# A change to a kernel

A Trainium2 kernel in raw Bass. Each change is traced through the code before it is run; then its result is given, and at the end why.

## The inputs

From the reference program:

~~~python
D_MODEL = 1024
BATCH = 1
SEQ = 256
DEPTH = 2
N_A = DEPTH // 2
N_B = DEPTH - N_A
HEAD_DIM = 64
CHUNK = 128
N_SG = 12
SG_WIDTH = N_SG * HEAD_DIM
DIL_PAIRS = ((128, 1), (512, 4), (2048, 16))
HEADS_PER_DIL = 4
N_DIL_HEADS = HEADS_PER_DIL * len(DIL_PAIRS)
DIL_Q_WIDTH = N_DIL_HEADS * HEAD_DIM
DIL_OUT_WIDTH = HEADS_PER_DIL * HEAD_DIM
N_MEM = 256
MEM_HEADS = 4
MEM_WIDTH = MEM_HEADS * HEAD_DIM
N_EXPERTS = 16
N_EXPERT_GROUPS = 4
EXPERTS_PER_GROUP = N_EXPERTS // N_EXPERT_GROUPS
TOP_K = 2
D_EXPERT = 1024
MOE_BLOCK = 128
ALPHA = (2 * DEPTH) ** 0.25
BETA = (8 * DEPTH) ** -0.25
LN_EPS = 1e-5
ATT_SCALE = 1.0 / math.sqrt(HEAD_DIM)
DEPTH_2 = 1
GRID_W = 64
MEM_LEN = 256
N_BRANCHES = 3
RET_HEADS = 4
RET_QK_DIM = 128
RET_V_DIM = 256
RET_CHUNK = 128
ROPE_BASE = 10000.0
NA_HEADS = 8
NA_HEAD_DIM = 64
NA_ROWS = 8
NA_COLS = 16
XA_HEADS = 4
XA_HEAD_DIM = 128
MOE_GROUPS = 4
MOE_EXPERTS_PER_GROUP = 4
MOE_TOP_K = 2
MOE_D_FF = 512
RMS_EPS = 1e-6
GN_EPS = 1e-5
def setup_inputs(seed=0):
    out = dict(first_inputs(seed))
    for name, value in second_inputs(seed + 1).items():
        if name != "x":
            out[name + "_2"] = value
    return out
def setup_inputs(seed=0):
    import zlib
    import numpy as np
    out = dict(_drawn_inputs(seed))
    spreads = {}
    factors = {'sg_ln_g': 8.0,
     'sg_ln_b': 2.734,
     'ret_norm_gain_2': 37.502,
     'na_rpb_2': 21.359,
     'g_mem_2': 8.0,
     'b_router_expert_2': 64.0,
     'g_final_2': 8.733,
     'g_ffn_2': 6.824,
     'b_router_group_2': 7.82}
    for name, (base, spread) in spreads.items():
        noise = np.random.default_rng([zlib.crc32(name.encode()), seed]).standard_normal(out[name].shape)
        drawn = base * np.exp(spread * noise) if base else spread * noise
        out[name] = jnp.asarray(drawn.astype(out[name].dtype))
    for name, factor in factors.items():
        out[name] = (out[name] * factor).astype(out[name].dtype)
    return out
~~~

## The kernel

This version passes the check below. Parts that the changes do not touch are left out, as marked.

~~~python
import math
import numpy as np
import concourse.bass as bass
from concourse import mybir
from concourse.alu_op_type import AluOpType as ALU
F32 = mybir.dt.float32
I32 = mybir.dt.int32
ACT = mybir.ActivationFunctionType
AX = mybir.AxisListType
P = 128
T, D = 256, 1024
TC, DC = T // P, D // P
DEPTH = 2
ALPHA = (2 * DEPTH) ** 0.25
LN_EPS, GN_EPS, RMS_EPS = 1e-5, 1e-5, 1e-6
HD = 64
# ... lines 17 to 20 left out
DIL_HEADS = 4
N_EXP, N_GRP, PER_GRP = 16, 4, 4
RET_HEADS, RET_QK, RET_V = 4, 128, 256
NA_HEADS, NA_ROWS, NA_COLS, GRID_W = 8, 8, 16, 64
XA_HEADS = 4
BIG = 1e30
RING = 6
# ... lines 28 to 35 left out
C_IDENT, C_FLIP, C_BEFORE, C_ONES, C_IOTA = 0, 128, 256, 384, 512
C_EARLIER, C_NAMASK, C_MHALF, C_ALPHA = 640, 656, 720, 728
C_N = 856
def constants():
# ... lines 40 to 62 left out
    half = RET_QK // 2
# ... lines 64 to 66 left out
    return {
        "const": c,
        "dist": np.ascontiguousarray(dist.astype(np.float32)),
        "later": np.ascontiguousarray(np.concatenate([fwd, bwd] + rope, 1).astype(np.float32)),
    }
SLOPES = [float(np.float32(2.0) ** np.float32(-8.0 * k / 12)) for k in range(1, 13)]
W_N = 15616
L0 = dict(memN=8960, memT=0, sgw=4096, swT=5632, u=7424, gv=8960, qmT=10496, oT=2048, p=11008, pT=12032, bs=14336)
# ... lines 75 to 81 stand in the diff
NA = dict(qT=3072, kT=6144, v=2048, gate=4096, p=11264, oT=7168, pT=0)
RET = dict(q=0, k=1024, qT=2048, kT=3072, v=4096, rg=6144, D=8192, sd=10240, tmp=11264, y=0, yT=4096, gate=2048)
W_AB, W_ROPE = 14336, 15360
# ... lines 85 to 89 left out
MOE = dict(h=0, silu=512, y=1024, hT=1536, pick=2048, pickg=2304, pickT=2560, acc=4224)
NORM_ORDER = ["gv", "ln1_0", "ln2_0", "mem", "ln1_1", "ln2_1", "mix", "gn", "ffn", "final"]
NORM_AT = {name: 2 * (n + 1) for n, name in enumerate(NORM_ORDER)}
def build(nc, a, out):
    from contextlib import ExitStack
    with ExitStack() as ctx:
# ... lines 96 to 99 left out
        xT = sb("xT", [P, DC, T])
        xe = xT[:].rearrange("p c t -> p (c t)").rearrange("p (b c s) -> p b c s", b=2, c=DC)
        mkv = sb("mkv", [P, DEPTH, 2, 512])
        prm = sb("prm", [P, 2, 2, D])
        con = sb("con", [P, C_N])
# ... lines 105 to 110 stand in the diff
        br2 = sb("br2", [P, TC, 20])
        dec = sb("dec", [P, 8])
        stats = sb("stats", [P, 8, 6])
        mv8 = sb("mv8", [P, 8, 2])
        var8 = sb("var8", [P, 8])
        rstd = sb("rstd", [P, 8])
# ... lines 117 to 129 left out
        psum_all = ctx.enter_context(nc.psum_tensor("psum", [P, 8, 512], F32))
        psum = [psum_all[:, i, :] for i in range(8)]
        RB = {"v": psum[0:4], "a": psum[4:8]}
        sems = {}
        def S(name):
            if name not in sems:
                sems[name] = ctx.enter_context(nc.semaphore(name))
            return sems[name]
        def W(at, *shape):
            n = int(np.prod(shape))
            ap = work[:, at:at + n]
            if len(shape) == 1:
                return ap
            names = "abc"[:len(shape)]
            return ap.rearrange(f"p ({' '.join(names)}) -> p {' '.join(names)}", **dict(zip(names, shape)))
        ident = con[:, C_IDENT:C_IDENT + P]
        flip = con[:, C_FLIP:C_FLIP + P]
        before = con[:, C_BEFORE:C_BEFORE + P]
# ... lines 148 to 181 left out
        class Attention:
# ... lines 183 to 201 left out
            def tiles(self, n):
# ... lines 203 to 209 left out
            def out(self, n):
                return self.out0 + n // 2 + 1
        att_0 = Attention(MEM_HEADS, HD, [L0["p"], L0["p"] + 512], [L0["pT"] + 512 * k for k in range(4)])
        att_m = Attention(MEM_HEADS, HD, L1_MEM["p"], L1_MEM["pT"])
        att_d = Attention(DIL_HEADS, HD, L1_DIL["p"], L1_DIL["pT"], order=(1, 0), sources=3)
        att_x = Attention(XA_HEADS, P, [XA["p"], XA["p"] + 512], [XA["pT"] + 512 * k for k in range(4)])
        att_n = Attention(NA_HEADS, HD, [NA["p"], NA["p"] + 512], [NA["pT"] + 512 * k for k in range(4)])
        def plus(a, b):
            return a + b if not isinstance(a, int) else b + a
        class Pass:
# ... lines 220 to 247 left out
            def sem(self, name):
                return S(("more_" if self.more else "moe_") + name)
# ... lines 250 to 263 left out
            def there(self, i, B):
                return self.sem("piece%d" % self.place[i]), plus(16 * (i // RAW + 1), B["piece"]) if self.more else self.landed[i]
# ... lines 266 to 291 left out
        def _(pe):
# ... lines 293 to 295 left out
            def bank(r, product=None, by=None):
                j = taken[r]
                taken[r] += 1
                if j >= BANKS:
                    pe.wait_ge(*emptied[r][j - BANKS])
                if by is None:
                    key = product + "_" + r
                    made[key] = made.get(key, 0) + 1
                    by = (S(key), made[key])
                emptied[r].append(by)
                return RB[r][j % BANKS]
            def full(r, ins):
                ins.then_inc(S(r + "_full"), 1)
                return (S(r + "_full"), taken[r])
            def wait_made(product):
                for r in "va":
                    if product + "_" + r in made:
                        pe.wait_ge(S(product + "_" + r), made[product + "_" + r])
# ... lines 314 to 321 stand in the diff
                        pe.wait_ge(S(loaded[t]), 16)
                    if norm is not None:
# ... lines 324 to 332 stand in the diff
                    ins = pe.matmul(b[:, cols_at[0]:cols_at[1]], lhsT=lhsT(c), rhs=rhs(c), start=(c == 0), stop=(c == k - 1))
                return ins
            def nat(w, act, k, n, r, product, pack=False):
                if not pack:
                    for t in range(TC):
                        done = tile(w, act, k, n, t, r, product)
                    return done
                b = bank(r, product)
# ... lines 341 to 350 left out
            def two_turned(w, act, k, j, r, product):
                b = bank(r, product)
                for cc in range(2):
                    f = (2 * j + cc) * P
                    ins = gemm(b, (cc * T, (cc + 1) * T), lambda c: w[:, c, f:f + P], lambda c: act[:, c, :], k)
                return full(r, ins)
            def as_cols(n, at=0, width=512):
                return chunk(n)[:, at:at + 8 * width].rearrange("p (c n) -> p c n", c=8)
            def as_rows(n):
                return chunk(n).rearrange("p (c n) -> p c n", c=4)
            def scores(A, n, q, keys, bias=None):
                t, heads = A.pairs[n]
                width = A.width(n)
                for first in range(0, A.sources, A.together(n)):
                    banks = []
# ... lines 366 to 388 left out
            def values(A, n, v):
                pe.wait_ge(S("att_pT_a"), max(A.upto[n], A.upto[n + 1]))
                b = bank("v", by=(S("att_o"), A.out(n)))
                for m in (n, n + 1):
                    t, heads = A.pairs[m]
                    pT, tiles = A.pT(m), A.tiles(m)
# ... lines 395 to 429 left out
            def keep(k, last):
                acc = W(MOE["acc"], TC, 2, 512)
# ... lines 432 to 440 left out
            def experts(ph, p, first, end, closing=False):
                sem, B = ph.sem, ph.base(p)
                g_bank, u_bank, y_bank, m_bank = psum[4:8]
                h, y, hT = W(MOE["h"], 512), W(MOE["y"], 512), W(MOE["hT"], 4, 2, CAP)
                pick, pickg, pickT = W(MOE["pick"], TC, P), W(MOE["pickg"], TC, P), W(MOE["pickT"], TC, P)
                F = ph.cols
                halves = range(DC // 2), range(DC // 2, DC)
                def gather(g, half, to):
                    pe.wait_ge(sem("pick"), plus(4 * (g + 1), B["pick"]))
                    for c in range(4):
                        at = (4 * half + c) * P
                        for t in range(TC):
                            ins = pe.matmul(to[:, c * P:(c + 1) * P], lhsT=x[:, t, at:at + P], rhs=pick[:, t, :],
                                            start=(t == 0), stop=(t == TC - 1))
                    ins.then_inc(sem("gathered"), 1)
                def piece(matrix, e, q):
                    i = ph.at(matrix, e, q)
                    pe.wait_ge(*ph.there(i, B))
# ... lines 459 to 463 left out
                def up(matrix, to, e, chunks):
                    per = PIECE // ph.width
                    for c in chunks:
                        q, b = divmod(c, per)
                        if b == 0:
                            piece(matrix, e, q)
                        w = ph.room(ph.at(matrix, e, q))[:, b * ph.width:(b + 1) * ph.width]
                        lhsT = xe[:, e // 2 % 2, c, e % 2 * CAP:(e % 2 + 1) * CAP]
                        ins = in_halves(to, F, lhsT, w, c == 0, c == DC - 1)
                        if b == per - 1:
                            ins.then_inc(sem("used"), 1)
                def down(e):
                    for c in range(2 * F // P):
# ... lines 477 to 479 left out
                        if b == 2 and ph.at("down", e, q) == ph.pieces - 1 and not ph.more:
                            pe.wait_ge(sem("tail"), 16 + B["tail"])
# ... lines 482 to 485 left out
                def scatter(e):
                    pe.wait_ge(sem("y"), plus(e + 1, B["y"]))
                    pe.wait_ge(sem("pickT"), plus(e + 1, B["pickT"]))
                    for t in range(TC):
                        for half in range(2):
                            rows_h = slice(half * CAP, (half + 1) * CAP)
                            ins = pe.matmul(psum[2 * t + half], lhsT=pickT[rows_h, t, :], rhs=y[rows_h, :],
                                            start=(e == 0 and not ph.more), stop=(e == N_EXP - 1 and closing))
                            if e == N_EXP - 1 and closing:
                                ins.then_inc(sem("scattered"), 1)
                def turn_h(e):
                    pe.wait_ge(sem("h"), plus(e + 1, B["h"]))
                    for c in range(F // P):
                        ins = pe.transpose(y_bank[:, c * P:(c + 1) * P], h[:, c * P:(c + 1) * P], ident)
# ... lines 500 to 532 stand in the diff
                    down(e)
                if end == N_EXP:
                    scatter(N_EXP - 1)
            def expert_layer(k):
# ... lines 537 to 540 left out
                early = N_EXP - LAST[k]
# ... lines 542 to 566 left out
            wait_made("memT")
            memT = W(L0["memT"], DC, T)
# ... lines 569 to 577 left out
            def mem_parts(qT, l):
                mk = mkv[:, l, 0, :].rearrange("p (c m) -> p c m", c=2)
# ... lines 580 to 586 left out
            wait_made("qm")
            wait_made("mkv")
# ... lines 589 to 614 left out
            pe.wait_ge(S("norm"), NORM_AT["gv"])
# ... lines 616 to 625 left out
            pe.wait_ge(S("att_o"), att_0.out(2))
            oT = W(L0["oT"], 2, T)
            pe.wait_ge(S("con_in"), 16)
            freed[n], freed[n + 1] = by_tiles([as_cols(n), as_cols(n + 1)], lambda c: xT[:, c, :] if c < 6 else oT[:, c - 6, :], DC, "z"); n += 2
            turn(x, DC, "xT", "ln1_0", between=lambda: turned(as_cols(n, 0, 256), memT, DC, 2, "a", "mkv"))
            pe.wait_ge(S("wr_in"), 16)
            route(wr, 16, 1, lambda: nat(as_cols(n, 2048, 256), memT, DC, 256, "a", "mkv", pack=True))
# ... lines 633 to 643 stand in the diff
            scores(att_m, 0, q, keys)
            w = as_cols(n)
            two_turned(w, xT, DC, 0, "a", "qkv")
            scores(att_m, 1, q, keys)
            turn_weights(att_m, 0)
            freed[n] = two_turned(w, xT, DC, 1, "a", "qkv"); n += 1
            scores(att_m, 2, q, keys)
            turn_weights(att_m, 1)
            w = as_cols(n)
            two_turned(w, xT, DC, 0, "a", "qkv")
            scores(att_m, 3, q, keys)
            values(att_m, 0, v)
            turn_weights(att_m, 2)
            freed[n] = two_turned(w, xT, DC, 1, "a", "qkv"); n += 1
# ... lines 658 to 663 stand in the diff
                return qT[head(hh), hh // 2, t * P:(t + 1) * P]
            def dil_k(h, g):
                hh = g * DIL_HEADS + h
# ... lines 667 to 680 left out
            scores(att_d, 3, dil_q, dil_k)
            turn_weights(att_d, 2)
            wait_made("qkv")
            values(att_d, 0, dil_v)
            turn_weights(att_d, 3)
            values(att_d, 2, dil_v)
            pe.wait_ge(S("att_o"), att_d.out(2))
# ... lines 688 to 696 stand in the diff
            expert_layer(1)
            n += phases[1].chunks
            freed[n] = nat(as_cols(n), memT, DC, 512, "a", "xa"); n += 1
            turn(W(XA["H"], TC, D), DC, "xT", "mix")
            wait_made("xT")
            freed[n] = turned(as_cols(n), xT, DC, 4, "a", "xa"); n += 1
            wait_made("xa")
            qT, kT, mv2 = W(XA["qT"], 4, T), mk2, W(XA["mv"], TC, 512)
# ... lines 705 to 738 left out
            pe.wait_ge(S("att_o"), att_x.out(2))
# ... lines 740 to 787 left out
            pe.wait_ge(S("att_o"), att_n.out(6))
# ... lines 789 to 831 left out
        def _(act):
            took = [0]
            counted = {}
            def bank():
                took[0] += 1
                act.wait_ge(S("a_full"), took[0])
                return RB["a"][(took[0] - 1) % BANKS]
# ... lines 839 to 842 left out
            def empty(dst, product, func=ACT.Copy, n=512, scale=None):
                b = bank()
                src = b[:, 0:n]
                if len(dst.shape) == 3:
                    src = src.rearrange("p (a b) -> p a b", a=dst.shape[1])
                kw = {} if scale is None else {"scale": scale}
                act.activation(dst, src, func, **kw).then_inc(S(product + "_a"), 1)
            def turn(dst, tiles, product, between=None):
                for job in range(1, tiles // 2, 2):
                    t, j = divmod(job, tiles // 4)
                    if t > 0 and between is not None:
                        between()
                    empty(dst[:, 4 * j:4 * j + 4, t * P:(t + 1) * P], product)
# ... lines 856 to 861 left out
            def weights(A, n):
                for a_ in range(2):
                    I = A.task(n, a_)
                    act.wait_ge(S("att_nm"), I + 1)
                    p = A.p(n)[:, a_, :]
                    src = A.bank[n, a_][:, 0:T] if A.sources == 1 else p
                    act.activation(p, src, ACT.Exp, bias=att_mx[:, I:I + 1], scale=-1.0,
                                   accum_out=att_sum[:, I:I + 1]).then_inc(S("att_p"), 1)
            def turn_weights(A, n):
                if n >= len(A.pT_at):
                    act.wait_ge(S("att_o"), A.out(n - len(A.pT_at)))
# ... lines 873 to 877 left out
            def routed(k):
                act.wait_ge(S("logit_max"), k)
                e, lgt, nm, sm = rt[:, 1, :], rt[:, 0, :], rsm[:, 0, :], rsm[:, 1, :]
                if k < 3:
                    for c in range(TC):
                        act.activation(e[:, c * 16:(c + 1) * 16], lgt[:, c * 16:(c + 1) * 16], ACT.Exp, bias=nm[:, c:c + 1],
                                       accum_out=sm[:, c:c + 1]).then_inc(S("logit_exp"), 1)
                else:
                    act.activation(rt[:, 3, :], rt[:, 2, :], ACT.Exp).then_inc(S("logit_exp"), 1)
                    act.activation(rsm[:, 3, :], rsm[:, 2, :], ACT.Exp).then_inc(S("logit_exp"), 1)
            def experts(ph, p, first, end):
# ... lines 889 to 895 stand in the diff
                def gate(e):
                    act.wait_ge(sem("used"), plus(ph.at("gate", e, ph.nq - 1) + 1, B["used"]))
                    if e > 0:
                        act.wait_ge(sem("h"), plus(e, B["h"]))
                    act.activation(silu[:, 0:F], g_bank[:, 0:F], ACT.Silu).then_inc(sem("silu"), 1)
# ... lines 901 to 914 stand in the diff
                    act.copy(y, y_bank).then_inc(sem("y"), 1)
            def expert_layer(k):
                early = N_EXP - LAST[k]
# ... lines 918 to 920 left out
                with act.If(fills > CAP):
                    experts(phases[k], None, early, N_EXP)
                    extras[k].again(act, experts)
                with act.Else():
# ... lines 925 to 931 stand in the diff
            gv, u = W(L0["gv"], TC, SGW), W(L0["u"], 6, T)
            empty(W(L0["qmT"], 2, T), "qm", scale=-HD ** -0.5)
            empty(gv[:, :, 512:SGW], "gv", ACT.Gelu)
# ... lines 935 to 947 left out
            turn(xT, DC, "xT", between=lambda: empty(mkv[:, 1, 0, :], "mkv"))
            routed(1)
            empty(mkv[:, 1, 1, :], "mkv")
            expert_layer(0)
            turn(xT, DC, "xT")
# ... lines 953 to 958 stand in the diff
            turn_weights(att_m, 0)
            empty(qT[:, 2:4, :], "qkv", scale=-HD ** -0.5)
            weights(att_m, 2)
            turn_weights(att_m, 1)
            empty(kT[:, 0:2, :], "qkv")
            weights(att_m, 3)
            turn_weights(att_m, 2)
# ... lines 966 to 971 stand in the diff
            turn_weights(att_d, 0)
            empty(v[:, 0, 0:512], "qkv")
            weights(att_d, 2)
            turn_weights(att_d, 1)
            empty(v[:, 1, 0:512], "qkv")
# ... lines 977 to 996 stand in the diff
            empty(qT[:, 0:2, :], "xa", scale=-P ** -0.5)
            empty(qT[:, 2:4, :], "xa", scale=-P ** -0.5)
            gate = W(XA["gate"], TC, D)
# ... lines 1000 to 1053 left out
            turn(W(RET["qT"], 4, T), 4, "rqk")
            turn(W(RET["kT"], 4, T), 4, "rqk")
            for h in range(RET_HEADS):
                empty(y[:, :, h * RET_V:(h + 1) * RET_V], "ret_y")
            gate = W(RET["gate"], TC, D)
            for half in range(2):
                nat(gate[:, :, half * 512:(half + 1) * 512], 512, "gate", ACT.Sigmoid)
            turn(W(RET["yT"], DC, T), DC, "oT")
# ... lines 1062 to 1068 stand in the diff
            for c in range(TC):
                for half in range(2):
                    act.wait_ge(phases[2].sem("scattered"), 4 * 2 + 2 * c + half + 1)
                    act.activation(W(MOE["acc"], TC, 2, 512)[:, c, half, :], psum[2 * c + half], ACT.Square,
                                   accum_out=att_sum[:, 2 * c + half:2 * c + half + 1]).then_inc(S("squared"), 1)
        @block.vector
        def _(dve):
            took = [0]
            counted = {"dve_step": 0, "centered": 0, "squared": 0, "rstd": 0, "att": 0, "sc": 0}
            def bank():
                took[0] += 1
                dve.wait_ge(S("v_full"), took[0])
                return RB["v"][(took[0] - 1) % BANKS]
# ... lines 1082 to 1090 left out
            def empty(dst, product, n=512):
                b = bank()
                src = b[:, 0:n]
                if len(dst.shape) == 3:
                    src = src.rearrange("p (a b) -> p a b", a=dst.shape[1])
                dve.tensor_copy(dst, src).then_inc(S(product + "_v"), 1)
            def turn(dst, tiles, product):
                for job in range(0, tiles // 2, 2):
                    t, j = divmod(job, tiles // 4)
                    empty(dst[:, 4 * j:4 * j + 4, t * P:(t + 1) * P], product)
# ... lines 1101 to 1103 left out
            def variance(at, var, eps, scale=None):
                if scale is None:
                    dve.tensor_scalar(var8[:, at], var, eps, None, ALU.add).then_inc(S("var"), 1)
                else:
                    dve.tensor_scalar(var8[:, at], var, scale, eps, ALU.mult, ALU.add).then_inc(S("var"), 1)
            def wait_rstd():
                counted["rstd"] += 1
                dve.wait_ge(S("rstd"), counted["rstd"])
# ... lines 1112 to 1118 left out
            def to_rows(dst, src, scalar, param, op1):
                for half in range(2):
                    cs = slice(half * 512, (half + 1) * 512)
                    ins = dve.scalar_tensor_tensor(out=by_rows(dst[:, cs], ROWS), in0=in_order(src[:, cs], ROWS), scalar=scalar,
                                                   in1=in_order(param[:, cs], ROWS), op0=ALU.mult, op1=op1)
                    ins.then_inc(S("norm" if half else "dve_step"), 1)
                counted["dve_step"] += 1
            def layer_norm(src, dst, width, slot, params, measured=False, from_psum=False, tiles=range(TC), via=None):
                w = width // 2
                g, b = prm[:, slot, 0, 0:width], prm[:, slot, 1, 0:width]
                for c in tiles:
# ... lines 1130 to 1134 left out
                    if c == 0:
                        dve.wait_ge(S(f"prm{slot}_in"), params)
# ... lines 1137 to 1148 left out
                    if via is None:
                        dve.scalar_tensor_tensor(out=dst[:, c, :], in0=dst[:, c, :], scalar=rstd[:, c:c + 1], in1=b,
                                                 op0=ALU.mult, op1=ALU.add).then_inc(S("norm"), 1)
                    else:
                        to_rows(dst[:, c, :], via[:, c, :], rstd[:, c:c + 1], b, ALU.add)
            def halves(of, width):
                return lambda c, half: of[:, c, half * width // 2:(half + 1) * width // 2]
            def rms_norm(src, dst, g, ready=None, by_row=False):
                for c in range(TC):
                    counted["squared"] += 1
                    dve.wait_ge(S("squared"), counted["squared"])
                    variance(slice(c, c + 1), var8[:, c:c + 1], RMS_EPS, 1.0 / D)
                    wait_rstd()
# ... lines 1162 to 1170 stand in the diff
                if A.sources == 1:
                    src = [bank()[:, 0:T] for a_ in range(2)]
                else:
                    src = [A.p(n)[:, a_, :] for a_ in range(2)]
# ... lines 1175 to 1184 left out
                for a_ in range(2):
                    I = A.task(n, a_)
                    if A.sources > 1:
                        dve.wait_ge(S("att_sc"), A.scored[n, (A.sources - 1) // A.together(n) * A.together(n), a_])
                    dve.tensor_reduce(att_mx[:, I:I + 1], src[a_], AX.X, ALU.min).then_inc(S("att_nm"), 1)
            def normal(A, n):
                for a_ in range(2):
                    I = A.task(n, a_)
# ... lines 1193 to 1196 left out
            def output(dst):
                b = bank()
                src = b[:, 0:T] if len(dst.shape) == 2 else b[:].rearrange("p (a b) -> p a b", a=2)
                dve.tensor_copy(dst, src).then_inc(S("att_o"), 1)
# ... lines 1201 to 1234 left out
            acc = W(MOE["acc"], TC, D)
# ... lines 1236 to 1265 left out
            def route_2(k):
                b = bank()
                full = rt[:, 8:10, 0:20]
                dve.wait_ge(S("br2_in"), 64)
                dve.tensor_tensor(full, b[:, 0:40].rearrange("p (c e) -> p c e", c=TC), br2[:], ALU.add).then_inc(S("logits_read"), 1)
# ... lines 1271 to 1296 left out
            def experts(ph, p, first, end, count=None):
                sem, B = ph.sem, ph.base(p)
                F = ph.cols
                silu, h = W(MOE["silu"], 512), W(MOE["h"], 512)
                pick, pickg = W(MOE["pick"], TC, P), W(MOE["pickg"], TC, P)
                u_bank = psum[5]
                def mark(g):
                    if g > 0:
                        dve.wait_ge(sem("gathered"), plus(2 * g, B["gathered"]))
# ... lines 1306 to 1309 left out
                def mark_gated(e):
                    if e > 0:
                        dve.wait_ge(sem("pick_turned"), plus(e, B["pick_turned"]))
                    for c in range(TC):
                        dve.tensor_scalar(pickg[:, c, :], iota, ph.slots[:, c, e:e + 1], gates[:, c, e:e + 1],
                                          ALU.is_equal, ALU.mult).then_inc(sem("pickg"), 1)
                if ph.more:
                    dve.tensor_scalar(slot_more[:], slot_more[:], -float(CAP), None, ALU.add).then_inc(sem("shift"), 1)
                    dve.wait_ge(sem("shift"), plus(1, B["shift"]))
                if first == 0:
                    mark(0)
                    mark_gated(0)
                    if count is not None:
                        count()
                    mark(1)
                for e in range(first, end):
                    dve.wait_ge(sem("silu"), plus(e + 1, B["silu"]))
                    dve.wait_ge(sem("used"), plus(ph.at("up", e, ph.nq - 1) + 1, B["used"]))
                    j = F // P
# ... lines 1329 to 1335 stand in the diff
            def expert_layer(k, count):
                early = N_EXP - LAST[k]
                experts(phases[k], None, 0, early, count)
                dve.wait_ge(S("slots"), k + 1)
                fills = dve.value_load(fullest[0:1, 0:1])
                with dve.If(fills > CAP):
                    experts(phases[k], None, early, N_EXP)
# ... lines 1343 to 1383 left out
            def add_residual(scale, then=None):
                for t in range(TC):
                    for half in range(2):
                        b, xs = residual(half, t)
                        if scale == 1.0:
                            ins = dve.tensor_tensor(acc[:, t, half * 512:(half + 1) * 512], xs, b[:], ALU.add)
                        else:
                            ins = dve.scalar_tensor_tensor(out=xs, in0=xs, scalar=scale, in1=b[:], op0=ALU.mult, op1=ALU.add)
# ... lines 1392 to 1399 left out
            turn(xT, DC, "xT")
# ... lines 1401 to 1403 left out
            turn(xT, DC, "xT")
            oT = W(L1["oT"], 4, T)
            dist = W(L1["dist"], 3, TC * T).rearrange("p g (t k) -> p g t k", t=TC)
            def slopes(g, h):
# ... lines 1408 to 1413 stand in the diff
            normal(att_m, 2)
            peaks(att_m, 3)
            output(oT[:, 2, :])
# ... lines 1417 to 1419 left out
            peaks(att_d, 0, slopes, dist)
            normal(att_d, 0)
            peaks(att_d, 1, slopes, dist)
            normal(att_d, 1)
            peaks(att_d, 2, slopes, dist)
            normal(att_d, 2)
            peaks(att_d, 3, slopes, dist)
# ... lines 1427 to 1440 stand in the diff
            def join(gate_at):
                gate = W(gate_at, TC, D)
                joins[0] += 1
                dve.wait_ge(S("gate_a"), 4 * joins[0])
                for half in range(2):
                    for t in range(TC):
                        cs = slice(half * 512, (half + 1) * 512)
                        b = bank()
# ... lines 1449 to 1488 left out
            def rotate(name, t):
                dst = W(RET[name], TC, 512)
# ... lines 1491 to 1548 left out
            for n, (t, vs) in enumerate(cells):
                ins = dve.tensor_scalar(y[:, t, vs], y[:, t, vs], rstd[:, n:n + 1], None, ALU.mult)
                ins.then_inc(S("norm" if n % RET_HEADS == RET_HEADS - 1 else "dve_step"), 1)
                if n % RET_HEADS < RET_HEADS - 1:
                    counted["dve_step"] += 1
            turn(W(RET["yT"], DC, T), DC, "oT")
# ... lines 1555 to 1561 stand in the diff
            dve.wait_ge(S("prm0_in"), 112)
            for c in range(TC):
                counted["squared"] += 2
                dve.wait_ge(S("squared"), counted["squared"])
                step(dve.tensor_tensor(var8[:, c:c + 1], att_sum[:, 2 * c:2 * c + 1], att_sum[:, 2 * c + 1:2 * c + 2], ALU.add))
                variance(slice(c, c + 1), var8[:, c:c + 1], RMS_EPS, 1.0 / D)
                wait_rstd()
                for half in range(2):
                    cs = slice(half * 512, (half + 1) * 512)
                    ins = dve.scalar_tensor_tensor(out=x[:, c, cs], in0=psum[2 * c + half], scalar=rstd[:, c:c + 1], in1=prm[:, 0, 0, cs],
                                                   op0=ALU.mult, op1=ALU.mult)
                    ins.then_inc(S("norm" if half else "dve_step"), 1)
# ... lines 1574 to 1576 left out
        def _(pool):
# ... lines 1578 to 1591 left out
            def load(k):
                if k >= 2:
                    pool.wait_ge(S("norm"), NORM_AT[last_use[k - 2]])
                for which, width, src in loads[k]:
                    pool.dma_start(prm[:, k % 2, which, 0:width], bc(src)).then_inc(S(f"prm{k % 2}_in"), 16)
# ... lines 1597 to 1618 left out
            def root(name, n=1):
                for c in range(TC if n == 1 else 1):
                    done[0] += 1
                    pool.wait_ge(S("var"), done[0])
                    if name != NORM_ORDER[0]:
                        pool.wait_ge(S("norm"), NORM_AT[name] - 2 * TC + 1 + c if n == 1 else NORM_AT[name] - TC)
                    pool.tensor_tensor(rstd[:, c:c + n], var8[:, c:c + n], mhalf[:, 0:n], ALU.pow).then_inc(S("rstd"), 1)
            root("gv")
# ... lines 1627 to 1637 stand in the diff
            load(6)
            root("ln2_1")
            root("mix")
# ... lines 1641 to 1643 left out
            for r in range(2):
                for h in range(NA_HEADS):
                    src = bass.AP(rpb.tensor, (h * n_r + 5 - r) * n_c + NA_COLS - 1 - (GRID_W - 1),
                                  [[1, GRID_W], [n_c, 6], [1, GRID_W]])
                    pool.dma_start(table[r * GRID_W:(r + 1) * GRID_W, h], src).then_inc(S("rpb_in"), 16)
            pool.dma_start(W(W_AB, W_N - W_AB), a["later"]).then_inc(S("later_in"), 16)
# ... lines 1650 to 1658 left out
        def _(sp):
            sp.dma_start(ident, a["const"][:, C_IDENT:C_IDENT + P]).then_inc(S("ident_in"), 16)
            for t in range(TC):
                sp.dma_start(W(L0["memN"], TC, D)[:, t, :], a["mem"][0, t * P:(t + 1) * P, :]).then_inc(S(f"mem{t}_in"), 16)
            def fill(n, parts):
                if n >= RING:
                    sp.wait_ge(*freed[n - RING])
                for (at, src), sem in zip(parts, ("first_k_in", "first_v_in") if n == 0 else [f"slot{n % RING}"] * 2):
                    dst = ring[:, n % RING, at:at + src.shape[1] * src.shape[2]].rearrange("p (c n) -> p c n", c=src.shape[1])
                    sp.dma_start(dst, src).then_inc(S(sem), 16)
# ... lines 1669 to 1675 stand in the diff
                    i = ph.at(matrix, e, q)
                    if ph.last[i] >= 0:
                        sp.wait_ge(sem("used"), plus(ph.last[i] + 1, B["used"]))
                    elif ph.place[i] >= RING:
                        for cleared in clear[phases.index(ph), ph.place[i] - RING]:
                            sp.wait_ge(*cleared)
                    elif not ph.more:
                        sp.wait_ge(*freed[ph.n0 + ph.on_ring.index(i) - RING])
                    if matrix == "down":
                        src, j = ph.wd[e, q * 512:(q + 1) * 512, :], ph.cols // P
                    else:
                        n = P * PIECE // ph.width
                        src, j = (ph.wg if matrix == "gate" else ph.wu)[e, q * n:(q + 1) * n, :], 4
                    src = src.rearrange("(b p j) n -> p b (j n)", p=P, j=j)
                    if i < ph.pieces - 1 or ph.more:
                        dst = ph.room(i).rearrange("p (b n) -> p b n", b=src.shape[1])
                        sp.dma_start(dst, src).then_inc(sem("piece%d" % ph.place[i]), 16)
                    else:
                        for half, name in enumerate(("piece%d" % ph.place[i], "tail")):
                            part = src[:, half] if src.shape[1] > 1 else src[:, 0, half * 2048:(half + 1) * 2048]
                            sp.dma_start(ph.room(i)[:, half * 2048:(half + 1) * 2048], part).then_inc(sem(name), 16)
# ... lines 1697 to 1706 left out
                if ph.more:
                    sp.wait_ge(sem("used"), plus(ph.per["used"], B["used"]))
                    sp.sem_inc(sem("loaded"), 1)
# ... lines 1710 to 1727 left out
            for c in range(TC):
                sp.wait_ge(S("norm"), NORM_AT["final"] - TC + 1 + c)
# ... lines 1730 to 1750 left out
~~~

## The check

Each version is built for the chip and then run in the instruction-level simulator with its race detector on. The run must end, and the outputs must be finite and agree with the reference within bounds. A version can fail by a data race, a semaphore race, a deadlock, NaN or inf, wrong values, a read of memory that it has not written, or a refusal by the build. The simulator fills memory that was never written with NaN and refuses most reads of bytes that still belong to an earlier tile.

## Change 1, to the kernel above

~~~diff
--- before.py
+++ after.py
@@ -75,7 +75,7 @@
 L1 = dict(dist=8192, oT=1536, qT=2560, kT=4096, v=5632, qmT=7168)
 L1_MEM = dict(p=(13568, 14080), pT=(15104, 7680))
 L1_DIL = dict(p=(0, 9728), pT=(11264, 10496, 13568, 12800))
-W_MEM2 = 13568
+W_JUNK = 0
 W_TAB = 8192
 W_COMB = 12288
 XA = dict(H=0, mv=2048, qT=3072, gate=4096, p=6144, oT=7168, pT=0)
@@ -105,6 +105,7 @@
         work = sb("work", [P, W_N])
         memT2 = mkv[:].rearrange("p l k (c t) -> p (l k c) t", t=T)
         mk2 = prm[:, 0, 1, :].rearrange("p (c t) -> p c t", t=T)
+        mem2 = [prm[:, 0, 1, :], mkv[:, 0].rearrange("p k n -> p (k n)")]
         wr = sb("wr", [P, DC, 16])
         wr2 = sb("wr2", [P, DC, 20])
         br = sb("br", [P, TC, 16])
@@ -314,8 +315,10 @@
             def chunk(n):
                 pe.wait_ge(S(f"slot{n % RING}"), landed[n])
                 return ring[:, n % RING, :]
-            def turn(src, tiles, product, norm=None, rings="va", loaded=None, between=None):
-                for t in range(TC):
+            def tile_of(src, t):
+                return src[t] if isinstance(src, list) else src[:, t, :]
+            def turn(src, tiles, product, norm=None, rings="va", loaded=None, between=None, which=range(TC), banks=None):
+                for t in which:
                     if t > 0 and between is not None:
                         between()
                     if loaded is not None:
@@ -324,9 +327,9 @@
                         pe.wait_ge(S("norm"), NORM_AT[norm] - TC + 1 + t)
                     for j in range(tiles // 4):
                         r = rings[(t * (tiles // 4) + j) % len(rings)]
-                        b = bank(r, product)
+                        b = bank(r, product) if banks is None else banks[r]
                         for c in range(4):
-                            ins = pe.transpose(b[:, c * P:(c + 1) * P], src[:, t, (4 * j + c) * P:(4 * j + c + 1) * P], ident)
+                            ins = pe.transpose(b[:, c * P:(c + 1) * P], tile_of(src, t)[:, (4 * j + c) * P:(4 * j + c + 1) * P], ident)
                         full(r, ins)
             def gemm(b, cols_at, lhsT, rhs, k):
                 for c in range(k):
@@ -500,33 +503,37 @@
                     ins.then_inc(sem("t_full"), 1)
                 def turn_pick(e):
                     pe.wait_ge(sem("pickg"), plus(2 * (e + 1), B["pickg"]))
-                    if e % 2 == 0 or e < N_EXP - 2:
-                        pe.wait_ge(sem("xe"), plus(min(N_EXP, e + 3), B["xe"]))
                     for t in range(TC):
-                        ins = pe.transpose(m_bank[:, t * P:(t + 1) * P], pickg[:, t, :], ident)
+                        ins = pe.transpose(u_bank[:, t * P:(t + 1) * P], pickg[:, t, :], ident)
                     ins.then_inc(sem("pick_turned"), 1)
+                def gather_next(e):
+                    g, half = (e + 3) // 2, (e + 1) % 2
+                    if g < N_EXP // 2:
+                        pe.wait_ge(sem("xe"), plus(2 * g + half, B["xe"]))
+                        gather(g, half, m_bank)
                 if first == 0:
                     gather(0, 0, m_bank)
                     gather(0, 1, y_bank)
-                    for half in range(2):
-                        pe.wait_ge(sem("xe"), plus(1 + half, B["xe"]))
-                        up("gate", g_bank, 0, halves[half])
+                    pe.wait_ge(sem("xe"), plus(1, B["xe"]))
+                    up("gate", g_bank, 0, halves[0])
+                    gather_next(-1)
+                    up("gate", g_bank, 0, halves[1])
                 for e in range(first, end):
-                    up("up", u_bank, e, halves[0])
+                    if e > 0:
+                        pe.wait_ge(sem("pickT"), plus(e, B["pickT"]))
+                    up("up", u_bank, e, range(DC))
+                    if e < N_EXP - 1:
+                        pe.wait_ge(sem("silu"), plus(e + 1, B["silu"]))
+                        up("gate", g_bank, e + 1, halves[0])
                     if e == 1 and not ph.more:
                         drain("v")
                     if e > 0:
                         scatter(e - 1)
                     if e == N_EXP - 1 and closing:
                         keep(phases.index(ph), False)
-                    if e < N_EXP - 2:
-                        gather(e // 2 + 1, e % 2, m_bank)
-                    up("up", u_bank, e, halves[1])
-                    if e < N_EXP - 1:
-                        pe.wait_ge(sem("silu"), plus(e + 1, B["silu"]))
-                        up("gate", g_bank, e + 1, halves[0])
                     turn_h(e)
                     turn_pick(e)
+                    gather_next(e)
                     if e < N_EXP - 1:
                         up("gate", g_bank, e + 1, halves[1])
                     pe.wait_ge(sem("hT"), plus(e + 1, B["hT"]))
@@ -633,11 +640,20 @@
             freed[n] = (S("a_full"), taken["a"]); n += 1
             expert_layer(0)
             n += phases[0].chunks
-            turn(x, DC, "xT", "ln2_0")
+            turn(x, DC, "xT", "ln2_0", which=[0])
             wait_made("xT")
+            later = {r: bank(r, "xT") for r in "va"}
+            b = bank("a", "qm")
+            w = as_cols(n)
+            for t in range(TC):
+                for cc in range(2):
+                    ins = gemm(b, (cc * T + t * P, cc * T + (t + 1) * P), lambda c: w[:, c, (2 + cc) * P:(3 + cc) * P],
+                               lambda c: xT[:, c, t * P:(t + 1) * P], DC)
+                if t == 0:
+                    turn(x, DC, "xT", "ln2_0", which=[1], banks=later)
+                    wait_made("xT")
+            full("a", ins)
             q, keys, v = mem_parts(W(L1["qmT"], 2, T), 1)
-            w = as_cols(n)
-            two_turned(w[:, :, 256:512], xT, DC, 0, "a", "qm")
             freed[n] = two_turned(w[:, :, 0:256], xT, DC, 0, "a", "qkv"); n += 1
             wait_made("qm")
             wait_made("mkv")
@@ -658,6 +674,7 @@
             turn_weights(att_m, 3)
             two_turned(as_cols(n, 0, 256), xT, DC, 0, "a", "qkv")
             values(att_m, 2, v)
+            turn(mem2, DC, "memT", "mem", rings="a")
             qT, kT, v = W(L1["qT"], 6, T), W(L1["kT"], 6, T), W(L1["v"], TC, SGW)
             def dil_q(h, t, g):
                 hh = g * DIL_HEADS + h
@@ -688,9 +705,8 @@
             oT = W(L1["oT"], 4, T)
             w = as_rows(n)
             _, freed[n] = by_tiles([w[:, :, half * 512:(half + 1) * 512] for half in range(2)], lambda c: oT[:, c, :], 4, "z"); n += 1
-            turn(W(W_MEM2, TC, D), DC, "memT", "mem", rings="a")
+            memT = memT2
             wait_made("memT")
-            memT = memT2
             turn(x, DC, "xT", "ln1_1", between=lambda: turned(as_cols(n)[:, :, 0:256], memT, DC, 2, "a", "xa"))
             route(wr, 16, 2, lambda: turned(as_cols(n)[:, :, 256:512], memT, DC, 2, "a", "xa"))
             freed[n] = (S("a_full"), taken["a"]); n += 1
@@ -889,7 +905,7 @@
                 sem, B = ph.sem, ph.base(p)
                 F = ph.cols
                 silu, y, hT, pickT = W(MOE["silu"], 512), W(MOE["y"], 512), W(MOE["hT"], 512), W(MOE["pickT"], T)
-                g_bank, y_bank, m_bank = psum[4], psum[6], psum[7]
+                g_bank, u_bank, y_bank, m_bank = psum[4:8]
                 def tokens(g, half, of):
                     act.wait_ge(sem("gathered"), plus(2 * g + half + 1, B["gathered"]))
                     act.copy(xe[:, g % 2, 4 * half:4 * half + 4, :], of.rearrange("p (c s) -> p c s", c=4)).then_inc(sem("xe"), 1)
@@ -901,14 +917,15 @@
                 if first == 0:
                     tokens(0, 0, m_bank)
                     tokens(0, 1, y_bank)
+                    tokens(1, 0, m_bank)
                     gate(0)
                 for e in range(first, end):
-                    if e < N_EXP - 2:
-                        tokens(e // 2 + 1, e % 2, m_bank)
                     act.wait_ge(sem("t_full"), plus(e + 1, B["t_full"]))
                     act.copy(hT[:, 0:F], y_bank[:, 0:F]).then_inc(sem("hT"), 1)
                     act.wait_ge(sem("pick_turned"), plus(e + 1, B["pick_turned"]))
-                    act.copy(pickT, m_bank[:, 0:T]).then_inc(sem("pickT"), 1)
+                    act.copy(pickT, u_bank[:, 0:T]).then_inc(sem("pickT"), 1)
+                    if e < N_EXP - 3:
+                        tokens((e + 3) // 2, (e + 1) % 2, m_bank)
                     if e < N_EXP - 1:
                         gate(e + 1)
                     act.wait_ge(sem("used"), plus(ph.at("down", e, ph.nq - 1) + 1, B["used"]))
@@ -925,7 +942,7 @@
                     extras[k].skip(act, "silu hT y pickT xe")
                     experts(phases[k], None, early, N_EXP)
             def square(src, junk, c):
-                act.activation(junk[:, c, :], src[:, c, :], ACT.Square, accum_out=var8[:, c:c + 1]).then_inc(S("squared"), 1)
+                act.activation(junk, src, ACT.Square, accum_out=var8[:, c:c + 1]).then_inc(S("squared"), 1)
             turn(W(L0["memT"], DC, T), DC, "memT")
             empty(mkv[:, 0, 1, :], "mkv")
             turn(xT, DC, "xT")
@@ -953,6 +970,9 @@
             qT, kT, v = W(L1["qT"], 6, T), W(L1["kT"], 6, T), W(L1["v"], TC, SGW)
             empty(W(L1["qmT"], 2, T), "qm", scale=-HD ** -0.5)
             empty(qT[:, 4:6, :], "qkv", scale=-HD ** -0.5)
+            for c in range(TC):
+                act.wait_ge(S("mem2_in"), 16 * (c + 1))
+                square(mem2[c], W(W_JUNK, D), c)
             weights(att_m, 0)
             empty(qT[:, 0:2, :], "qkv", scale=-HD ** -0.5)
             weights(att_m, 1)
@@ -966,6 +986,10 @@
             empty(kT[:, 2:4, :], "qkv")
             turn_weights(att_m, 3)
             empty(kT[:, 4:6, :], "qkv")
+            act.wait_ge(S("a_full"), took[0] + 4)
+            for t in range(TC):
+                for j in range(0, DC, 4):
+                    empty(memT2[:, j:j + 4, t * P:(t + 1) * P], "memT")
             weights(att_d, 0)
             empty(v[:, :, 512:SGW], "qkv")
             weights(att_d, 1)
@@ -977,20 +1001,13 @@
             turn_weights(att_d, 2)
             weights(att_d, 3)
             turn_weights(att_d, 3)
-            act.wait_ge(S("mem2_in"), 16)
-            for c in range(TC):
-                square(W(W_MEM2, TC, D), xT[:].rearrange("p (c k) t -> p c (k t)", c=TC), c)
-            memT, mk = memT2, mk2
-            for t in range(TC):
-                for j in range(0, DC, 4):
-                    empty(memT[:, j:j + 4, t * P:(t + 1) * P], "memT")
-            turn(xT, DC, "xT", between=lambda: empty(mk[:, 0:2, :], "xa"))
+            turn(xT, DC, "xT", between=lambda: empty(mk2[:, 0:2, :], "xa"))
             routed(2)
-            empty(mk[:, 2:4, :], "xa")
+            empty(mk2[:, 2:4, :], "xa")
             expert_layer(1)
             for c in range(TC):
                 act.wait_ge(S("norm"), NORM_AT["ln2_1"] - TC + 1 + c)
-                square(x, W(XA["H"], TC, D), c)
+                square(x[:, c, :], W(XA["H"], TC, D)[:, c, :], c)
                 empty(W(XA["mv"], TC, 512)[:, c, :], "xa")
             turn(xT, DC, "xT")
             qT = W(XA["qT"], 4, T)
@@ -1062,7 +1079,7 @@
             turn(xT, DC, "xT")
             for c in range(TC):
                 act.wait_ge(S("z_v"), 4 * 2 + 2 * (c + 1))
-                square(W(MOE["acc"], TC, D), W(RET["y"], TC, D), c)
+                square(W(MOE["acc"], TC, D)[:, c, :], W(RET["y"], TC, D)[:, c, :], c)
             turn(xT, DC, "xT")
             routed(3)
             expert_layer(2)
@@ -1162,9 +1179,9 @@
                     if c == 0 and ready is not None:
                         dve.wait_ge(*ready)
                     if by_row:
-                        to_rows(dst[:, c, :], src[:, c, :], rstd[:, c:c + 1], g, ALU.mult)
+                        to_rows(dst(c), src(c), rstd[:, c:c + 1], g, ALU.mult)
                     else:
-                        dve.scalar_tensor_tensor(out=dst[:, c, :], in0=src[:, c, :], scalar=rstd[:, c:c + 1], in1=g,
+                        dve.scalar_tensor_tensor(out=dst(c), in0=src(c), scalar=rstd[:, c:c + 1], in1=g,
                                                  op0=ALU.mult, op1=ALU.mult).then_inc(S("norm"), 1)
             def peaks(A, n, slopes=None, dist=None):
                 t, heads = A.pairs[n]
@@ -1329,7 +1346,7 @@
                     dve.tensor_tensor(by_rows(h[:, 0:F], j), in_order(silu[:, 0:F], j), in_order(u_bank[:, 0:F], j), ALU.mult).then_inc(sem("h"), 1)
                     if e < N_EXP - 1:
                         mark_gated(e + 1)
-                    if e % 2 == 1 and e < N_EXP - 3:
+                    if e % 2 == 0 and e < N_EXP - 4:
                         mark(e // 2 + 2)
                 if end == N_EXP:
                     dve.wait_ge(sem("pick_turned"), plus(N_EXP, B["pick_turned"]))
@@ -1408,6 +1425,7 @@
                 return SLOPES[g * DIL_HEADS + h]
             peaks(att_m, 0)
             normal(att_m, 0)
+            rms_norm(mem2.__getitem__, mem2.__getitem__, prm[:, 0, 0, :], (S("prm0_in"), 80))
             peaks(att_m, 1)
             normal(att_m, 1)
             peaks(att_m, 2)
@@ -1427,14 +1445,12 @@
             normal(att_d, 3)
             output(oT[:, 0, :])
             output(oT[:, 1, :])
-            mem2 = W(W_MEM2, TC, D)
-            rms_norm(mem2, mem2, prm[:, 0, 0, :], (S("prm0_in"), 80))
             add_residual(ALPHA, lambda t: layer_norm(None, x, D, 1, 64, measured=True, tiles=[t], via=W(W_CENTERED, TC, D)))
             turn(xT, DC, "xT")
             count = route_1(2)
             expert_layer(1, count)
             layer_norm(summed(1), x, D, 1, 96, from_psum=True)
-            rms_norm(x, W(XA["H"], TC, D), prm[:, 0, 0, :], (S("prm0_in"), 96))
+            rms_norm(lambda c: x[:, c, :], lambda c: W(XA["H"], TC, D)[:, c, :], prm[:, 0, 0, :], (S("prm0_in"), 96))
             turn(xT, DC, "xT")
             comb = W(W_COMB, TC, D)
             joins = [0]
@@ -1555,7 +1571,7 @@
             join(RET["gate"])
             turn(xT, DC, "xT")
             add_residual(1.0)
-            rms_norm(acc, x, prm[:, 1, 1, :], by_row=True)
+            rms_norm(lambda c: acc[:, c, :], lambda c: x[:, c, :], prm[:, 1, 1, :], by_row=True)
             turn(xT, DC, "xT")
             count = route_2(3)
             expert_layer(2, count)
@@ -1627,11 +1643,11 @@
             load(2)
             root("ln1_0")
             root("ln2_0")
+            load(4)
+            for c in range(TC):
+                pool.dma_start(mem2[c], a["mem_2"][0, c * P:(c + 1) * P, :]).then_inc(S("mem2_in"), 16)
             pool.dma_start(W(L1["dist"], 3 * TC * T), a["dist"]).then_inc(S("dist_in"), 16)
             load(3)
-            load(4)
-            pool.wait_ge(S("att_o"), att_d.out(2))
-            pool.dma_start(W(W_MEM2, TC, D), a["mem_2"][0].rearrange("(c p) n -> p c n", p=P)).then_inc(S("mem2_in"), 16)
             root("mem")
             root("ln1_1")
             load(5)
@@ -1669,7 +1685,7 @@
             mixed = [(S("mix"), N_SG // 2), (S("att_o"), att_0.out(2))]
             attended = [(S("att_o"), att_d.out(2))]
             clear = {(0, 0): mixed, (0, 1): mixed, (0, 2): [(S("norm"), NORM_AT["ln1_0"])],
-                     (1, 0): attended, (1, 1): attended, (1, 2): [(S("norm"), NORM_AT["ln1_1"]), (S("memT_a"), 6)]}
+                     (1, 0): attended, (1, 1): attended, (1, 2): [(S("norm"), NORM_AT["ln1_1"])]}
             def expert_stream(ph, p, first=0, end=N_EXP):
                 sem, B = ph.sem, ph.base(p)
                 def load(matrix, e, q):
~~~

### Trace

1. Hunks in order.
- Constants: `W_MEM2` goes, `W_JUNK = 0` arrives.
- Buffers: `mem2` is a list, `prm[:,0,1,:]` and `mkv[:,0]`.
- PE `turn`: gains `which`, `banks`, `tile_of`.
- PE `experts`: pick transposes move from `m_bank` to `u_bank`; gathers move into `gather_next`.
- PE layer 1: `ln2_0` turn is split by token tile around the qm product; the memory turn moves up behind `values(att_m, 2, v)`.
- ACT: experts reordered; squares of `mem2` move before `weights(att_m, 0)`; memT copies follow a wait on `a_full`.
- DVE: `rms_norm` takes functions; memory norm moves up; `mark` parity changes.
- Pool: `load(4)` moves up, and two DMAs on `mem2_in` replace one.
- SP: `clear` loses `("memT_a", 6)`.

2. Expert gathers. The sequence is (0,0), (0,1), (1,0) from `gather_next(-1)`, then e=0: (1,1), e=1: (2,0), e=12: (7,1), e=13: g=8, none. ACT `tokens` follows the same list, stopping at `e < 13`. `gather_next(0)` waits `xe` >= 3, so the m_bank copy of (1,0) is done before (1,1) overwrites it. This matches.

3. Is `xe` ready for each product? Gate of expert 2, first half, needs 3 copies and e=0 waited 3; its second half needs 4 and `gather_next(1)` waits 4. At e=13 no `xe` wait remains, while gate 14's second half needs copy 16. PE has waited `silu` >= 14, and ACT issues `gate(13)` after `tokens(7, 1)`. The Trainium skill calls ScalarE's queue strict FIFO, and the silu increment comes from the later activation, so this closes on that order. Rewriting `xe[0]` for group 2 follows `gathered`, which follows the expert 0 and 1 products in matmul order.

4. `u_bank`: does the pick transpose overwrite live data? `turn_h(e)` has already waited `h` >= e+1, the DVE read of `u_bank`. The next `up` waits `pickT` >= e, ACT's read. Both directions are ordered. The pickT wait for e is met by ACT iteration e-1, which needs only earlier PE work, so no cycle appears.

5. DVE `mark`: e=0 writes group 2 after `gathered` >= 4, that is after (1,1), which PE issues right after `turn_pick(0)`. The last is e=10, group 7. PE `gather(2,0)` at e=1 can therefore proceed. No deadlock. The order of `used` pieces stays up, gate, down.

6. Split `ln2_0`. Tile 0 takes banks v and a and both are emptied; `later` then reserves one v and one a bank, and `b` the next a bank. `full` for the later a bank comes before `full("a", ins)`, which is the order ACT empties them (turn, then qm). The four column ranges of `b` run one after another: c=0 clears bits, not data, so finished ranges stay. Column ranges (cc*256 + t*128) tile 512 once. It closes.

7. Memory buffer reuse. `memT2[:, 0:4]` is `mkv[:, 0]`, the same bytes as `mem2[1]`. Does ACT's first memT copy overwrite the second tile before PE turns it? ACT runs `act.wait_ge(S("a_full"), took[0] + 4)` first, and `rings="a"` puts all four transposed blocks on a banks, so all four are complete. `memT2[:, 4:8]` is `mkv[:, 1]`, read last by `values(att_m, 2, v)`, issued before the turn; matmuls complete in program order. `mk2` over `mem2[0]` is written later still.

8. Junk, `W(0, 1024)`: old MoE `h` and `silu` lie there. The DMA behind the squares follows `load(4)`; its printed gate is `pool.wait_ge(S("norm"), NORM_AT[last_use[k - 2]])`. The `last_use` list is left out. `prm0_in` targets 64 for an earlier norm and 80 for memory suggest slot 0's previous user is `ln2_0`, after the scatter. Later att_d writes by DVE at 0 come after its `squared` waits. Both squares now write the same 1024 columns from one engine; nobody reads them, and the FIFO keeps them in sequence.

9. DVE and Pool order: `rms_norm` waits `squared`, Pool reaches `root("mem")` after `load(3)`, whose gate is an earlier norm. PE's turn waits `NORM_AT["mem"] - TC + 1 + t`. No cycle is visible in the printed lines.

10. `mem2_in`. Pool issues, with no wait between them:
`for c in range(TC): pool.dma_start(mem2[c], ...).then_inc(S("mem2_in"), 16)`.
ACT waits `act.wait_ge(S("mem2_in"), 16 * (c + 1))`, so c=0 waits for 16 and c=1 for 32. Is the 16 certain to be the first DMA's? Each is a 128-partition transfer whose 16 engines each add 1 as they finish. The Trainium skill's DMA page says that two DMAs in flight sharing one semaphore can meet such a wait before the earlier one has landed: for example 14 increments from the first and 2 from the second make 16. Then ACT's square would read `mem2[0]` while partitions are still being written.

11. Does anything else order it? Between `load(4)` and the second DMA there is no Pool wait, and both go out back to back. ACT has no other wait touching the first DMA. One queue is not an ordering: the same page says that nothing orders DMAs across the 16 engines. DVE's own in-place scale of `mem2[0]` comes after ACT's `squared`, so it inherits the gap, at least until the c=1 total of 32.

12. Comparison with the other printed semaphores: `mem{t}_in` gives each tile its own name; `first_k_in` and `first_v_in` are split; `piece` and `tail` are split; `br2_in` is waited at 64, and `prm0_in` at totals including all parts of a load. The removed code used one DMA with one wait of 16. Thus the intermediate wait on a shared count is new here.

13. SP `clear`: the removed `memT_a` term guarded the old work-region tile; the new tile is in `mkv` and `prm`, so nothing in the ring's extra room depends on it.

14. Weighing. The bank rotations, expert reorder and aliases close. The single open fault is step 10: the wait for 16 on `mem2_in` can be met by a mixture of two unordered DMAs. It is present on every schedule as an ambiguous wait, and the stale read of `mem2[0]` is its consequence. The forecast is a semaphore race; a simulator that lands same-queue DMAs strictly in order would be the way to a pass.

Verdict before the run: it fails with a semaphore race (chance of passing: 20 in 100).

### Result

The version failed with a semaphore race.

~~~text
SemaphoreRace: Activation (I-11023) waits for semaphore $199 mem2_in >= 16, which can be met by Pool (I-14522) (incremented it to 16) and also by Pool (I-14523) (incremented it to 32): on hardware the wait may pass after either.
~~~

## Trying a fix

Step 10 found it. I-14522 and I-14523 are the two Pool DMAs into `mem2[0]` and `mem2[1]`; Activation I-11023 is the c=0 wait for 16. A repair must wait for a count that only both can reach, 32, which needs no further semaphore.

~~~diff
--- before.py
+++ after.py
@@ -972,5 +972,5 @@
             empty(qT[:, 4:6, :], "qkv", scale=-HD ** -0.5)
             for c in range(TC):
-                act.wait_ge(S("mem2_in"), 16 * (c + 1))
+                act.wait_ge(S("mem2_in"), 16 * TC)
                 square(mem2[c], W(W_JUNK, D), c)
             weights(att_m, 0)
~~~

With `TC` = 2 both waits ask for 32, the whole of both transfers, so no mixture meets them early. Pool issues both DMAs before its later roots and loads, so the larger count adds no visible cycle. The remaining risk is a second fault hidden by this one: junk columns at 0, the split `ln2_0` turn, or the reordered expert banks. Their printed orders appear to close, so a pass is likely. Chance of passing: 77 in 100.

The patched version failed with a data race.

~~~text
RaceCondition: Single-core race (core 0)
WRITE(work) without proper synchronization with prior op WRITE(work) which is Activation instruction #115, but this WRITE is only synchronized with Activation instructions through #112.
Prior Instruction I-11023 : ACT Activation wait:S[mem2_in]>=32 out=[dt.float32@work_set:[[15616, 128], [1, 1024]], dt.float32@var8_set:[[8, 128], [1, 1]]] in=[dt.float32@prm_set+1024:[[4096, 128], [1, 1024]], 0, 1, 0] func=ActivationFunctionType.Square  update:S[squared]++1
Current Instruction I-11025 : ACT Activation wait:S[mem2_in]>=32 out=[dt.float32@work_set:[[15616, 128], [1, 1024]], dt.float32@var8_set+1:[[8, 128], [1, 1]]] in=[dt.float32@mkv_set:[[2048, 128], [1, 1024]], 0, 1, 0] func=ActivationFunctionType.Square  update:S[squared]++1
~~~

### A second try, on top of the first

The run shows that the first fault is gone: both waits read 32, and a fault behind it shows. The two Activation squares, I-11023 (#115) and I-11025, each write all 1024 columns at `work` offset 0. The current write is synchronized only through #112, and its sole wait, on `mem2_in`, says nothing about #115. Change 1 set this off: `square` now takes `junk` whole and the loop passes `W(W_JUNK, D)` for both tiles, where the old code wrote `junk[:, c, :]`. Step 8 leaned on the FIFO, which the check does not accept as completion. The repair can supply separate junk, or a wait on the first square or an explicit drain between the two. Columns 1024 to 2047 held MoE `y` and `hT`, finished before the `ln2_0` turn. The other printed `square` calls already index by `c`.

~~~diff
--- before.py
+++ after.py
@@ -973,5 +973,5 @@
             for c in range(TC):
                 act.wait_ge(S("mem2_in"), 16 * TC)
-                square(mem2[c], W(W_JUNK, D), c)
+                square(mem2[c], W(W_JUNK + c * D, D), c)
             weights(att_m, 0)
             empty(qT[:, 0:2, :], "qkv", scale=-HD ** -0.5)
~~~

The squares now write columns 0 to 1023 and 1024 to 2047, so they share no byte; `var8` was already split. `att_d` scores at 0 and `oT[:, 0:2, :]` at 1536 are written later, after DVE has waited for both squares. `qT` starts at 2560. The new risk is a left-out user of columns 1024 to 2047, or another fault further on in the reordered experts or the memory turn; both look less likely than a pass. Chance of passing: 77 in 100.

The patched version passed the check.

The run confirms that 32 on `mem2_in` together with separate junk columns passes; the patched version was not run on a chip. The last patch removes the overlap of the two writes and adds no order. By the printed lines nobody reads the values that the squares leave in `work`, so the separate columns change no output: they meet the check's rule, while the wait for 32 removes the fault that a chip could meet. The wait from the first try gives up one overlap: the first square may no longer run while the second tile loads. A semaphore per tile would keep it, so the first try is too strict in saying that a repair must wait for 32. A wait on `squared` between the squares was another place to mend.

## Why change 1 failed

A wait for a count proves a transfer only if the other increments that may be in flight cannot meet it without the whole of that transfer's. By the Trainium skill's DMA page the engines post their increments separately, so while both transfers share the semaphore with nothing to order them, only their full total serves. Before the change one transfer had the semaphore to itself.

The second rule is the race check's: two ScalarE writes to the same bytes need a shown completion between them, although they are on one engine. This is not so for every engine: the matmuls of one sum in `gemm` write the same PSUM columns with no wait between them. Separate columns for the two tiles had made that unnecessary.

A chip could be harmed too: the first `square` could read partitions of `mem2[0]` that have not arrived, a stale read of the kind that page reports on trn2.

The trace in hindsight. The forecast was right about the first failure, and step 10 decided it with the real cause.

Step 8 closed the shared junk columns on FIFO order, and step 14 called step 10 the single open fault. The run after the first try contradicts both: with the wait at 32, the check refused the two squares' writes to the same columns. The patched version keeps those columns apart.

Step 8 takes slot 0's previous user from a `prm0_in` target of 64 that stands in no printed line; memory's 80, one increment of 16 above it, agrees with that target.

Step 12 is too broad in "the intermediate wait on a shared count is new here": `prm0_in` is already waited at 80, 96 and 112, running totals of one shared count. What is new is a wait for part of what is in flight together. For `prm0_in`, `load` has a `norm` wait before a slot's next DMAs; the `mem2_in` pair has none.

Step 8 also leans on the left-out `last_use` and on unseen att_d writes, and step 13 on a guess about the ring's extra room.

To carry over. When one DMA is split into several on the same semaphore, check that every wait asks for the total of all that can be in flight together, or that a wait or a separate semaphore stands between them. When a scratch output loses its index, look for a wait between its writers, even if both are on one engine such as ScalarE and even if nobody reads it.
